# A change to a kernel

A Trainium2 kernel in raw Bass. Each change is traced through the code before it is run; then its result is given, and at the end why.

## The inputs

From the reference program:

~~~python
D_MODEL = 2048
BATCH = 1
SEQ = 512
DEPTH = 1
DEC_BATCH = 8
DEC_SEQ = 1
PAST_LEN = 4096
PAGE_SIZE = 128
MIX_WIDTH = D_MODEL
POOL_WIDTH = D_MODEL // 4
POOL_WINDOWS = (2, 4, 8, 16)
POOL_GROUPS = len(POOL_WINDOWS)
POOL_GROUP_DIM = POOL_WIDTH // POOL_GROUPS
POOL_STATE = max(POOL_WINDOWS) - 1
CONV_WIDTH = D_MODEL // 4
CONV_K = 3
ATT_WIDTH = MIX_WIDTH - POOL_WIDTH - CONV_WIDTH
HEAD_DIM = 128
N_HEADS = ATT_WIDTH // HEAD_DIM
D_FF = ((8 * D_MODEL // 3 + 255) // 256) * 256
FFN_K = 3
QBLOCK = 128
EPS = 1e-6
D_IN = POOL_WIDTH + 3 * CONV_WIDTH + 3 * ATT_WIDTH + N_HEADS
kernel_name = "hybrid_pool_conv_fox_step"
_drawn_inputs = setup_inputs
def setup_inputs(seed: int = 0) -> dict:
    key = jax.random.key(seed)
    ks = jax.random.split(key, 32)
    f32 = jnp.float32
    n_pages = PAST_LEN // PAGE_SIZE
    n_used = DEC_BATCH * n_pages
    n_pool = n_used + max(1, n_used // 4)
    nrm = lambda k, shape: jax.random.normal(k, shape, f32)
    perm = jax.random.permutation(ks[0], n_pool)[:n_used]
    page_table = perm.reshape(DEC_BATCH, n_pages).astype(jnp.int32)
    return {
        "x_prompt": nrm(ks[1], (BATCH, SEQ, D_MODEL)),
        "x_sample": nrm(ks[2], (DEC_BATCH, DEC_SEQ, D_MODEL)),
        "cache_k": nrm(ks[3], (DEPTH, n_pool, PAGE_SIZE, N_HEADS, HEAD_DIM)),
        "cache_v": nrm(ks[4], (DEPTH, n_pool, PAGE_SIZE, N_HEADS, HEAD_DIM)),
        "cache_logf": jax.nn.log_sigmoid(2.5 + nrm(ks[5], (DEPTH, n_pool, PAGE_SIZE, N_HEADS))),
        "state_pool": nrm(ks[6], (DEPTH, DEC_BATCH, POOL_STATE, POOL_WIDTH)),
        "state_conv": nrm(ks[7], (DEPTH, DEC_BATCH, CONV_K - 1, CONV_WIDTH)),
        "state_ffn": nrm(ks[8], (DEPTH, DEC_BATCH, FFN_K - 1, D_FF)),
        "page_table": page_table,
        "norm1_g": 1.0 + 0.05 * nrm(ks[9], (DEPTH, D_MODEL)),
        "w_in": nrm(ks[10], (DEPTH, D_MODEL, D_IN)) * D_MODEL ** -0.5,
        "b_f": jax.random.uniform(ks[11], (DEPTH, N_HEADS), f32, 1.0, 4.0),
        "pool_w": nrm(ks[12], (DEPTH, POOL_GROUPS, POOL_GROUP_DIM, POOL_GROUP_DIM)) * POOL_GROUP_DIM ** -0.5,
        "pool_scale": 1.0 + 0.05 * nrm(ks[13], (DEPTH, POOL_WIDTH)),
        "conv_w": nrm(ks[14], (DEPTH, CONV_K, CONV_WIDTH)) * CONV_K ** -0.5,
        "q_norm_g": 1.0 + 0.05 * nrm(ks[15], (DEPTH, HEAD_DIM)),
        "k_norm_g": 1.0 + 0.05 * nrm(ks[16], (DEPTH, HEAD_DIM)),
        "out_norm_g": 1.0 + 0.05 * nrm(ks[17], (DEPTH, MIX_WIDTH)),
        "w_o": nrm(ks[18], (DEPTH, MIX_WIDTH, D_MODEL)) * MIX_WIDTH ** -0.5,
        "norm2_g": 1.0 + 0.05 * nrm(ks[19], (DEPTH, D_MODEL)),
        "w_up": nrm(ks[20], (DEPTH, D_MODEL, 2 * D_FF)) * D_MODEL ** -0.5,
        "ffn_conv_w": nrm(ks[21], (DEPTH, FFN_K, D_FF)) * FFN_K ** -0.5,
        "ffn_conv_b": 0.02 * nrm(ks[22], (DEPTH, D_FF)),
        "w_down": nrm(ks[23], (DEPTH, D_FF, D_MODEL)) * D_FF ** -0.5,
    }
def setup_inputs(seed=0):
    import zlib
    import numpy as np
    out = dict(_drawn_inputs(seed))
    spreads = {}
    factors = {'pool_scale': 2.98, 'ffn_conv_b': 7.335}
    for name, (base, spread) in spreads.items():
        noise = np.random.default_rng([zlib.crc32(name.encode()), seed]).standard_normal(out[name].shape)
        drawn = base * np.exp(spread * noise) if base else spread * noise
        out[name] = __import__('jax').numpy.asarray(drawn.astype(out[name].dtype))
    for name, factor in factors.items():
        out[name] = (out[name] * factor).astype(out[name].dtype)
    return out
~~~

## The kernel

This version passes the check below. Parts that the changes do not touch are left out, as marked.

~~~python
import concourse.bass as bass
import numpy as np
from concourse import mybir
from contextlib import ExitStack
F32 = mybir.dt.float32
F32R = mybir.dt.float32r
I32 = mybir.dt.int32
ALU = mybir.AluOpType
ACT = mybir.ActivationFunctionType
AX = mybir.AxisListType
P = 128
D_MODEL = 2048
SEQ = 512
DEC = 8
T = SEQ + DEC
# ... lines 16 to 18 left out
PAST = 4096
PAGES = PAST // P
# ... lines 21 to 24 left out
KT = D_MODEL // P
FT = D_FF // P
FG = 4
# ... lines 28 to 36 left out
RING = 4
# ... lines 38 to 41 left out
TAIL = HEAD0 + HEADS * HSTEP
KEY0 = 2
K_RATE = 2
def page_slots():
    keys, values, k_end, v_end = {}, {}, [], []
    for n in range(DEC * PAGES):
        keys.setdefault(KEY0 + n // K_RATE, []).append(n)
    for r in range(DEC):
        k_end.append(KEY0 + (PAGES * (r + 1) - 1) // K_RATE)
    at = 0
    for r in range(DEC):
        at = max(at, k_end[r] + 4)
        done = 0
        while done < PAGES:
            rate = ((2 if at % 2 == 0 else 0) if at < CHUNKS else (2 if at % 3 else 0) if at < k_end[-1] else
                    (4 if at % 2 == 0 else 2))
            take = min(rate, PAGES - done)
            if take:
                values[at] = [r * PAGES + done + i for i in range(take)]
            done += take
            at += 1
        v_end.append(at - 1)
    return keys, values, k_end, v_end
KEYS, VALUES, K_END, V_END = page_slots()
OUT0 = TAIL + 3
OUT_CHUNKS = 32
SLOTS = OUT0 + OUT_CHUNKS
# ... lines 69 to 89 left out
def hybrid_layer_kernel(nc, a, o):
    ctx = ExitStack()
    with ctx:
# ... lines 93 to 104 left out
        kring = r1[:, 0:RING * 1024].rearrange("p (s n) -> p s n", s=RING)
        vring = r1[:, KT * T - RING * 1024:KT * T].rearrange("p (s n) -> p s n", s=RING)
# ... lines 107 to 124 left out
        ptr = sb("ptr", [1, DEC * PAGES], I32)
        pti = sb("pti", [P, 2], I32)
        fraw = sb("fraw", [P, KT, HEADS])
        S = sb("S", [P, PAGES, HEADS])
        pr = sb("pr", [P, PAGES, HEADS])
# ... lines 130 to 193 left out
        w_hi, w_lo, w_used = sems("weight_head_ready weight_rest_ready weight_chunk_used")
# ... lines 195 to 203 left out
        k_loaded = [sem(f"k_page_loaded{j}") for j in range(RING)]
        v_loaded = [sem(f"v_page_loaded{j}") for j in range(RING)]
        k_used, v_used = sems("k_page_used v_page_used")
# ... lines 207 to 209 left out
        c_se, c_mx, c_dg, c_sub, c_p, c_ps = sems(
            "scores_biased page_max_ready sequence_max_diagonal scores_shifted "
            "probs_ready probs_summed")
        o_rows, o_zero = sems("o_rows_ready o_rows_zeroed")
# ... lines 214 to 243 left out
        w_o_v = a["w_o"].rearrange("l (k p) n -> p (l k) n", p=P)
        w_up_v = a["w_up"].rearrange("l (k p) n -> p (l k) n", p=P)
        w_down_v = a["w_down"].rearrange("l (k p) n -> p (l k) n", p=P)
        k_pages = a["cache_k"].rearrange("l g t h d -> (l g) t (h d)")
        v_pages = a["cache_v"].rearrange("l g t h d -> (l g) t (h d)")
        lf_pages = a["cache_logf"].rearrange("l g t h -> (l g) (t h)")
        N_POOL = k_pages.shape[0]
        R_Q, R_IN, R_O, R_F = 0, 4, 20, 28
# ... lines 252 to 291 left out
        at = [0, P, 3 * P, 6 * P, 10 * P]
        probs2 = [auxL[:, at[i]:at[i + 1]] for i in range(4)]
# ... lines 294 to 296 left out
        def head_slot(s):
            return divmod(s - HEAD0, HSTEP) if HEAD0 <= s < TAIL else None
        def pool_slot(s):
            g, j = divmod(s - MIX0, 3)
            return g if j == 0 and 0 <= g < POOL_G else None
        def conv_slot(s):
            g, j = divmod(s - MIX0 - 1, 3)
            return g if j == 0 and 0 <= g < CONV_T else None
        def x2(t):
            if t < 8:
                return xT[:, t, 0:SEQ]
            at = 4096 + (t - 8) * SEQ if t < 14 else (t - 14) * SEQ
            return work[:, at:at + SEQ]
# ... lines 310 to 331 left out
        def _(pool):
# ... lines 333 to 348 left out
            tv = tri.rearrange("p (a c) -> p a c", c=PAGES)
            cst.inc(pool.affine_select(out=tv, in_=tv, compare_op=ALU.is_ge, fill=0.0, base=PAGES - 1,
                                       pattern=[[PAGES, P // PAGES], [0, PAGES]], channel_multiplier=-1))
# ... lines 352 to 360 left out
            sv = sel.rearrange("p (a c) -> p a c", c=PAGES)
            cst.inc(pool.affine_select(out=sv, in_=sv, compare_op=ALU.is_equal, fill=0.0, base=0,
                                       pattern=[[-1, DEC], [0, PAGES]], channel_multiplier=1))
            assert cst.value() == N_CONST + 2, cst.value()
            for c in range(2):
                pool.indirect_dma_start(lf[:, c, :], None, lf_pages,
                                        bass.IndirectOffsetOnAxis(ap=pti[:, c:c + 1], axis=0)).then_inc(e_loaded, 16)
# ... lines 368 to 382 left out
                pool.wait_ge(r_copied, n + 1)
                pool.dma_start(dst, src).then_inc(r_stored, 16)
            pool.wait_ge(z_act, 3)
            for b in range(DEC):
                pool.dma_start(o["ffn_sample"][0, b, 1, :].rearrange("(t n) -> t n", n=P),
                               astrows[:, b, :]).then_inc(states_copied, 16)
            for j in range(2):
                pool.dma_start(o["ffn_prompt"][0, 0, j, :].rearrange("(t n) -> t n", n=P),
                               astrows[:, DEC + j, :]).then_inc(states_copied, 16)
            pool.wait_ge(states_copied, 16 * 13)
            pool.wait_ge(f_stored, 48)
            pool.wait_ge(r_stored, 96)
        @block.sync
        def _(sp):
            sp.dma_start(xr[0:DEC, 3, :], a["x_sample"].rearrange("b t d -> (b t) d")).then_inc(xs_loaded, 16)
            xp = a["x_prompt"].rearrange("b (j p) d -> (b j) p d", p=P)
            for j in range(3):
                sp.dma_start(xr[:, j, :], xp[j]).then_inc(x_loaded[j], 16)
            pv = stg[:, :, :].rearrange("p a b -> p (a b)")
            def rows(lo, n, ap):
                at, row = (0, lo) if lo < P else (lo // P, lo % P)
                sp.dma_start(pv[row:row + n, at * P:(at + 1) * P], ap).then_inc(prow_loaded, 16)
            rows(G1, 16, a["norm1_g"][0].rearrange("(k p) -> k p", p=P))
            rows(G2, 16, a["norm2_g"][0].rearrange("(k p) -> k p", p=P))
            rows(GO, 16, a["out_norm_g"][0].rearrange("(k p) -> k p", p=P))
            rows(PS, 4, a["pool_scale"][0].rearrange("(k p) -> k p", p=P))
            for j in range(3):
                rows(CW + 4 * j, 4, a["conv_w"][0, j].rearrange("(k p) -> k p", p=P))
            rows(QG, 1, a["q_norm_g"])
            rows(KG, 1, a["k_norm_g"])
            for j in range(2):
                rows(P + j * FT, FT, a["ffn_conv_w"][0, j].rearrange("(k p) -> k p", p=P))
            rows(2 * P, FT, a["ffn_conv_w"][0, 2].rearrange("(k p) -> k p", p=P))
            rows(2 * P + FT, FT, a["ffn_conv_b"][0].rearrange("(k p) -> k p", p=P))
            sp.dma_start(bf[:, :], a["b_f"].rearrange("l h -> h l"),
                         allow_slow_non_contiguous=True).then_inc(small_loaded, 16)
            sp.dma_start(ptr[:, :], a["page_table"].rearrange("(o b) g -> o (b g)", o=1)).then_inc(small_loaded, 16)
            sp.dma_start(pti[:, :], a["page_table"].rearrange("(c b) g -> (b g) c", c=2),
                         allow_slow_non_contiguous=True).then_inc(small_loaded, 16)
            sp.dma_start(qg8, a["q_norm_g"].broadcast_to([DEC, HD])).then_inc(small_loaded, 16)
            sp.wait_ge(x_full, 1)
            sp.dma_start(xr[:, 3, :], xp[3]).then_inc(x_loaded[3], 16)
            sp.dma_start(fraw[:, :, :], w_in_v[:, :, T_F * P:T_F * P + HEADS]).then_inc(f_loaded, 16)
            def load_raw(n, slot, source, col, k=KT, width=2 * P):
                if n >= 2:
                    sp.wait_ge(w_lo, n * 4 - 4)
                if R_O + 2 <= n <= R_F + 1:
                    sp.wait_ge(ws_full, n - R_O - 1)
                sp.dma_start(wraw[:, slot, :].rearrange("p (k n) -> p k n", k=k),
                             source[:, :, bass.ds(col, width)]).then_inc(w_loaded[slot], 16)
            for n in range(2):
                load_raw(n, n, w_in_v, (T_Q + 4 + 2 * n) * P)
# ... lines 435 to 442 stand in the diff
            sp.wait_ge(small_loaded, 64)
            load_raw(2, 0, w_in_v, (T_Q + 4) * P)
            sp.wait_ge(q_step, Q_DONE)
            sp.dma_start(scrq, qrows).then_inc(q_stored, 16)
            sp.wait_ge(n_lo, KT)
            sp.wait_ge(x_spilled, 16)
            def load_q(r):
                if r >= 2:
                    sp.wait_ge(k_used, (r - 1) * PAGES + PRIME)
                sp.dma_start(qcur[r % 2], scrq[r:r + 1, :].broadcast_to([P, HEADS * HD])).then_inc(q_loaded[r % 2], 16)
            def weights(s):
                n, late = divmod(s + 7, 4)
                if late == 0 and 3 <= n < R_O:
                    t = 2 * n
                    load_raw(n, n % 2, w_in_v, tile_at(t) * P)
            sp.wait_ge(q_stored, 16)
            load_q(0)
            load_q(1)
            for s in range(KEY0, SLOTS):
                weights(s)
                for r in range(2, DEC):
                    if s == K_END[r - 1] - 4:
                        load_q(r)
                if s in (HEAD0 + 14, HEAD0 + 18):
                    m = (s - HEAD0 - 14) // 4
                    if m == 0:
                        sp.wait_ge(r_stored, 96)
# ... lines 470 to 480 stand in the diff
                    sp.dma_start(xT[:, 0:8, 0:SEQ], res[:, 0:8, 0:SEQ]).then_inc(res_loaded, 16)
                    sp.dma_start(work[:, 4096:7168].rearrange("p (k t) -> p k t", k=6),
                                 res[:, 8:14, 0:SEQ]).then_inc(res_loaded, 16)
                    sp.dma_start(xS, res[:, :, SEQ:T]).then_inc(res_loaded, 16)
                if s == OUT0 + 1:
                    sp.wait_ge(x_lo, KT)
# ... lines 487 to 497 stand in the diff
                sp.wait_ge(v_used, DEC * PAGES + i + 1)
                sp.dma_start(vring[:, i, :], w_o_v[:, 10 + i // 2, 1024 * (i % 2):1024 * (i % 2 + 1)])\
                   .then_inc(v_loaded[i], 16)
            sp.wait_ge(w_lo, 4 * R_F)
            sp.wait_ge(ws_full, 8)
            sp.dma_start(wraw[:, 1, :].rearrange("p (k n) -> p k n", k=2), out_rows(8)).then_inc(w_loaded[1], 16)
            sp.wait_ge(v_used, DEC * PAGES + PRIME)
            sp.dma_start(strows, a["state_ffn"].rearrange("l b j (t n) -> t (l b j) n", n=P)).then_inc(g_states, 16)
            sp.wait_ge(w_lo, 4 * R_F + 4)
            sp.dma_start(wraw[:, 0, :].rearrange("p (k n) -> p k n", k=2), out_rows(12)).then_inc(w_loaded[0], 16)
            sp.wait_ge(y_norm, Y_O1)
            sp.dma_start(wraw[:, 1, :].rearrange("p (k n) -> p k n", k=2), out_rows(14)).then_inc(w_loaded[1], 16)
            sp.wait_ge(x2_ready, KT + 1)
            sp.dma_start(xT[:, 8:14, 0:SEQ], work[:, 4096:7168].rearrange("p (k t) -> p k t", k=6)).then_inc(x2_moved, 16)
            sp.dma_start(xT[:, 14:16, 0:SEQ], work[:, 0:2 * SEQ].rearrange("p (k t) -> p k t", k=2)).then_inc(x2_moved, 16)
            sp.wait_ge(y_norm, Y_O3)
            load_raw(R_F + 1, 1, w_up_v, D_FF)
            def down(i, n, slot, m):
                sp.wait_ge(w_lo, n * 4 - 4)
                rows_ = w_down_v[:, bass.ds(i * FG, FG), 1024 * m:1024 * (m + 1)]
                sp.dma_start(wraw[:, slot, :].rearrange("p (k n) -> p k n", k=FG), rows_).then_inc(w_loaded[slot], 16)
            def ffn_body(i, more):
                n = i * 6 + R_F
                load_raw(n + 2, 0, w_up_v, i * (FG * P) + 2 * P)
                load_raw(n + 3, 1, w_up_v, i * (FG * P) + (D_FF + 2 * P))
                if more:
                    load_raw(n + 4, 0, w_up_v, i * (FG * P) + FG * P)
                    down(i, n + 5, 1, 0)
                    down(i, n + 6, 0, 1)
                    load_raw(n + 7, 1, w_up_v, i * (FG * P) + (FG * P + D_FF))
                else:
                    down(i, n + 4, 0, 0)
                    down(i, n + 5, 1, 1)
            for i in range(GROUPS - 1):
                ffn_body(i, True)
            ffn_body(GROUPS - 1, False)
            yp = o["y_prompt"].rearrange("b (j p) d -> p (b j) d", p=P)
            for q in range(4):
                n = OUT_BLOCKS * (q + 1)
                sp.wait_ge(z_rows, (n + 1) // 2)
                sp.wait_ge(z_rows_act, n // 2)
                sp.dma_start(yp[:, :, q * 512:(q + 1) * 512], orow[:, q]).then_inc(z_stored, 16)
            sp.dma_start(o["y_sample"].rearrange("b t d -> (b t) d"), srow).then_inc(z_stored, 16)
            sp.wait_ge(z_stored, 80)
        norm_groups = [(0, KT, G1, D_MODEL), (0, KT, G2, D_MODEL)]
        norm_first = [0, 16]
        mix_groups = [(0, 4, 512), (4, 8, 512), (8, 16, 1024)]
        @block.tensor
        def _(pe):
            def mm(out, lhsT, rhs, start=True, stop=True):
                return pe.matmul(out, lhsT, rhs, start=start, stop=stop)
            def tr(out, in_, n):
                return pe.transpose(out, in_, ident[0:n, 0:n])
            pe.sem_inc(w_used, 4)
            pe.sem_inc(v_used, PRIME)
# ... lines 553 to 559 left out
            for i in range(16):
                j, g = divmod(i, 4)
# ... lines 562 to 615 left out
                return last
            def first_tiles(g, t, normed, us, before=None):
                for u in us:
                    pe.wait_ge(acc_free[u], t)
                for kt in range(KT):
                    half = kt // 8
                    if before is not None:
                        before(kt)
                    pe.wait_ge(n_lo, normed + kt + 1)
                    if kt % 8 == 0:
                        pe.wait_ge(w_lo, g + 2 * us[-1] + half + 1)
                    for u in us:
                        last = products(2 * u + half, u, kt)
                        if u == 0 and kt == 7:
                            last.then_inc(w_used, 1)
                last.then_inc(w_used, 2 * len(us) - 1)
            def chunk(g, c, t, u, half):
                if half == 0:
                    pe.wait_ge(acc_free[u % 2], t)
                pe.wait_ge(w_lo, g + (c + 1))
                for k in range(8):
                    last = products(c % 4, u % 2, 8 * half + k)
                last.then_inc(w_used, 1)
            def tile(t):
                for half in range(2):
                    chunk(0, 2 * t + half, t // 2 + 1, t, half)
            def biases_full(ns):
                pe.wait_ge(e_bias, 1)
                for i in ns:
                    if i >= 2:
                        pe.wait_ge(e_kept, i - 1)
                    for n in range(4):
                        c, h = divmod(4 * i + n, HEADS)
                        last = tr(ps[:, 4 + i % 2, n * P:(n + 1) * P], lfE[:, c, h, :], P)
                    last.then_inc(e_full, 1)
            first_tiles(0, 1, 0, (0,), f_part)
            def logf_columns():
                pe.wait_ge(f_cum, 1)
                for j in range(4):
                    tr(ps[:, 4, j * HEADS:(j + 1) * HEADS], lgv[:, j * P:(j + 1) * P], HEADS)
                tr(ps[0:DEC, 4, 64:72], lgv[:, SEQ:T], HEADS).then_inc(f_cols, 1)
            def tails():
                pe.wait_ge(f_kept, 2)
                pe.wait_ge(e_scan, 1)
                pe.wait_ge(const_ready, N_CONST + 2)
                for c in range(2):
                    mm(ps[:, 5, c * HEADS:(c + 1) * HEADS], tri[:, :], Pc[:, c, 1024 - HEADS:1024], True, False)
                    last = mm(ps[:, 5, c * HEADS:(c + 1) * HEADS], sel[:, c * P:(c + 1) * P], lfS[:, :], False, True)
                last.then_inc(e_tail, 1)
            def value_page(r, p):
                pe.wait_ge(v_loaded[p % RING], r * (16 * PAGES // RING) + 16 * (p // RING + 1))
                for c in range(2):
                    lane = 32 * (2 * (p % 2) + c)
# ... lines 669 to 674 stand in the diff
                if MISC_N[s] > 1:
                    pe.wait_ge(m_read, MISC_N[s] - 1)
                if s - 1 in K_LAST:
                    pe.wait_ge(c_mx, K_LAST[s - 1] + 1)
                    last = tr(ps[0:HEADS, 7, 0:P], mx8[:, :], P)
                if s - 2 in K_LAST:
                    pe.wait_ge(c_dg, K_LAST[s - 2] + 1)
                    last = mm(ps[:, 7, P:P + HEADS], ones[0:HEADS, :], diag[:, :])
                if s - 4 in K_LAST:
                    pe.wait_ge(c_ps, K_LAST[s - 4] + 1)
                    last = mm(ps[:, 7, 136:144], ones[:, :], ps8[:, :])
                if s - 1 in V_LAST:
                    pe.wait_ge(o_rows, V_LAST[s - 1] + 1)
                    for h in range(HEADS):
                        last = mm(ps[:, 7, 144 + h:145 + h], osb[:, (h % 4) * P:(h % 4 + 1) * P], quad[:, h:h + 1])
                last.then_inc(m_written, 1)
            def states():
                for b in range(2):
                    pe.wait_ge(acc_free[b], CHUNKS // 4 + 1)
                pe.wait_ge(p_states, 48)
                for g in range(POOL_G):
                    tr(ps[:, 0, g * 120:(g + 1) * 120], strow[:, g * P:(g + 1) * P], 120)
                    last = tr(ps[:, 1, g * 16:(g + 1) * 16], cstrow[:, g * P:(g + 1) * P], 16)
                last.then_inc(p_tr, 1)
                pe.wait_ge(s_sq, 1)
                mm(ps[:, 6, 0:64], ones[:, :], sm[:, :, :].rearrange("p h b -> p (h b)")).then_inc(s_sum, 1)
            def sample_rows(n):
                src = ((lambda h: kSn[:, h, :]), (lambda h: projS[:, T_V + h, :]))[n]
                if n == 0:
                    pe.wait_ge(s_pd, 1)
                    mm(ps[:, 6, 64:128], ones[:, :], t3p).then_inc(s_sc, 1)
                    pe.wait_ge(p_stT, 2)
                else:
                    pe.wait_ge(r_copied, 1)
                for h in range(HEADS):
                    last = tr(ps[0:DEC, h // 4, (h % 4) * P:(h % 4 + 1) * P], src(h), P)
                last.then_inc(r_full, 1)
            def state_rows(n):
                if n == 0:
                    pe.wait_ge(r_copied, 2)
                    for g in range(POOL_G):
                        last = tr(ps[0:POOL_STATE, 0, g * P:(g + 1) * P], ub[:, g, 528 - POOL_STATE:528], P)
                    last.then_inc(r_full, 1)
                    for g in range(POOL_G):
                        last = tr(ps[0:DEC, 1, g * P:(g + 1) * P], projS[:, T_U + g, :], P)
                    last.then_inc(r_full, 1)
                else:
                    pe.wait_ge(r_copied, 4)
                    pe.wait_ge(v_done, CONV_T)
                    for j in range(CONV_T):
                        last = tr(ps[0:2, 0, j * P:(j + 1) * P], zl4[:, 2 * j:2 * j + 2], P)
                    last.then_inc(r_full, 1)
                    for j in range(CONV_T):
                        last = tr(ps[0:DEC, 1, j * P:(j + 1) * P], zs4[:, DEC * j:DEC * (j + 1)], P)
                    last.then_inc(r_full, 1)
            def pool_mix(g):
                pe.wait_ge(p_pooled, g + 1)
                if g:
                    pe.wait_ge(p_y, 2 * g)
                mm(ps[:, 2, :], poolw[:, g, :], pooled[:, 0:SEQ])
                mm(ps[:, 3, 0:DEC], poolw[:, g, :], pooled[:, SEQ:T]).then_inc(p_mm, 1)
            def rows_of(h, n):
                if n == 0:
                    pe.wait_ge(h_loaded[h % 2], 16 * (h // 2 + 1))
                    if h == 0:
                        pe.wait_ge(r_copied, 6)
                        pe.wait_ge(p_y, 2 * POOL_G)
                pe.wait_ge(h_rowsC, 2 * h + n)
                for j in range(4):
                    last = tr(ps[:, 3, j * P:(j + 1) * P], qkv[h % 2][:, 2 - n, j * P:(j + 1) * P], P)
                last.then_inc(h_rowsF, 1)
            def head(h, stage):
                b = h % 2
                if stage == 0:
                    rows_of(h, 0)
                if stage == 1:
                    pe.wait_ge(h_sq, h + 1)
                    if h:
                        pe.wait_ge(h_done, h)
                        pe.wait_ge(h_pC, 4 * h)
                    else:
                        pe.wait_ge(s_pd, 2)
                    mm(ps[:, 6, :], ones[:, :], sqs[b][:, 0, :])
                    mm(ps[:, 2, :], ones[:, :], sqs[b][:, 1, :]).then_inc(h_sum, 1)
                if stage == 2:
                    pe.wait_ge(h_cm, h + 1)
                    pe.wait_ge(h_ln, h + 1)
                    for i in range(4):
                        s = scores_ps(i)
                        mm(s, ones[0:HEADS, :], cmh[:, 0:(i + 1) * P], True, False)
                        last = mm(s[:, i * P:(i + 1) * P], ident[:, :], cmask[:, :], False, False)
                    last.then_inc(h_bias, 1)
                if stage == 3:
                    pe.wait_ge(h_qk, h + 1)
                    for i in range(4):
                        last = mm(scores_ps(i), qkv[b][:, 0, i * P:(i + 1) * P], qkv[b][:, 1, 0:(i + 1) * P], False, True)
                    last.then_inc(h_S, 1)
                    rows_of(h, 1)
                if stage == 5:
                    pe.wait_ge(h_pn, h + 1)
                    pe.wait_ge(h_e, h + 1)
                    for i in range(4):
                        for k in range(i + 1):
                            last = tr(scores_ps(i)[:, k * P:(k + 1) * P], probs2[i][:, k * P:(k + 1) * P], P)
                        last.then_inc(h_pT, 1)
                if stage == 6:
                    pe.wait_ge(h_pC, 4 * h + 4)
                    pe.wait_ge(h_rowsC, 2 * h + 2)
# ... lines 783 to 789 stand in the diff
                    pe.wait_ge(acc_free[u], CHUNKS // 4 + 1 + t // 2)
                if c == 2:
                    pe.wait_ge(x_rb, 3)
                pe.wait_ge(w_lo, CHUNKS + c + 1)
                for k in range(8):
                    kt = 8 * half + k
                    if c < 2:
                        pe.wait_ge(x_lo, kt + 1)
                    block_h = wh[:, c % 4, k * P:(k + 1) * P]
                    block_l = wl[:, c % 4, k * P:(k + 1) * P]
# ... lines 800 to 806 stand in the diff
                    pe.wait_ge(ws_kept, n)
                else:
                    pe.wait_ge(y_norm, Y_N)
                for k in range(8):
                    lane = 32 * (k % 4)
                    last = mm(ps[lane:lane + DEC, 5, 0:256], gS[:, k * DEC:(k + 1) * DEC],
                              wraw[:, n % 2, 256 * k:256 * (k + 1)], k < 4, k >= 4)
                last.then_inc(ws_full, 1)
            def sample_out_columns(n):
                pe.wait_ge(ws_kept, n + 1)
                for j in range(2):
                    at = (2 * n + j) * DEC
                    last = mm(ps[:, 6, at:at + DEC], wtmp[:, j * P:(j + 1) * P], lane8[:, :])
                last.then_inc(ws_tr, 1)
            def sample_out_attention(k0, rows):
                for k in (k0, k0 + 1):
                    for c in range(4):
                        last = mm(ps[32 * c:32 * c + DEC, 5, :], gS[:, k * DEC:(k + 1) * DEC], rows(k - k0, c),
                                  k == 8, k == KT - 1)
                return last
            def mix_totals(gs):
                for g in gs:
                    lo, hi, _ = mix_groups[g]
                    if g < 2:
                        pe.wait_ge(x_sum, 8)
                    else:
# ... lines 833 to 843 stand in the diff
                        sample_out_columns(c // 4)
                if s == 3:
                    logf_columns()
                if s == 7:
                    tails()
                if s == 9:
                    biases_full((0, 1))
                if s == 10:
                    biases_full((2, 3))
                if s == 16:
                    pe.wait_ge(q_step, QO_SQ)
                    mm(ps[:, 6, 0:64], ones[:, :], sm[:, :, :].rearrange("p h b -> p (h b)")).then_inc(q_step, 1)
                if s == CHUNKS:
                    states()
                if s in (CHUNKS + 2, CHUNKS + 3):
                    sample_rows(s - CHUNKS - 2)
                if s in (MIX0 + 5, MIX0 + 11):
                    state_rows((s - MIX0 - 5) // 6)
# ... lines 862 to 867 stand in the diff
                    mix_totals((0, 1))
                    pe.wait_ge(y_norm, Y_SQ)
                    pe.wait_ge(h_rowsC, 2 * HEADS)
                    mm(ps[:, 3, 0:64], ones[:, :], sqS[:, 0:64]).then_inc(y_norm, 1)
                if s == TAIL + 1:
                    mix_totals((2,))
# ... lines 874 to 888 stand in the diff
            norm(1)
            def first_ffn_tiles(g):
                def between(u, kt):
                    if (u, kt) == (0, 1):
                        pe.wait_ge(y_norm, YA_N)
                        pe.wait_ge(ws_kept, 8)
                        pe.wait_ge(w_loaded[1], 16 * (R_O // 2 + 6))
                        sample_out_attention(8, lambda k, c: wraw[:, 1, 2048 * k + 512 * c:2048 * k + 512 * (c + 1)])
                        for i in range(RING):
                            pe.wait_ge(v_loaded[i], 16 * (DEC * PAGES // RING + 1))
                        sample_out_attention(10, lambda k, c: vring[:, 2 * k + c // 2, 512 * (c % 2):512 * (c % 2 + 1)])\
                            .then_inc(y_norm, 1)
                    if (u, kt) == (0, 5):
                        pe.wait_ge(w_loaded[0], 16 * (R_F // 2 + 3))
                        sample_out_attention(12, lambda k, c: wraw[:, 0, 2048 * k + 512 * c:2048 * k + 512 * (c + 1)])\
                            .then_inc(y_norm, 1)
                    if (u, kt) == (0, 10):
                        pe.wait_ge(w_loaded[1], 16 * (R_O // 2 + 7))
                        sample_out_attention(14, lambda k, c: wraw[:, 1, 2048 * k + 512 * c:2048 * k + 512 * (c + 1)])\
                            .then_inc(y_norm, 1)
                    if (u, kt) == (0, 13):
                        pe.wait_ge(y_norm, Y_OUT)
                        for t in range(KT):
                            last = mm(ps[:, 7, 256 + t * DEC:256 + (t + 1) * DEC], osb[:, (t % 4) * P:(t % 4 + 1) * P],
                                      ident[:, 32 * (t // 4):32 * (t // 4) + DEC])
                        last.then_inc(y_norm, 1)
                    if (u, kt) == (1, 0):
                        pe.wait_ge(y_norm, Y2_SQ)
                        mm(ps[:, 3, 0:P], ones[:, :], sqS).then_inc(y_norm, 1)
                        pe.wait_ge(g_states, 16)
                        for s in range(2 * DEC):
                            last = tr(ps[:, 6 + s // 11, (s % 11) * FT:(s % 11 + 1) * FT], strows[:, s, :], FT)
                        last.then_inc(g_tr, 1)
                for b in range(2):
                    if b:
                        pe.wait_ge(y_norm, Y2_LO)
                    for u in range(2):
                        if b == 0:
                            pe.wait_ge(acc_free[u], T_FF // 2 + 1)
                            pe.wait_ge(w_lo, g + 2 * u + 2)
                        for kt in range(KT):
                            if b == 0:
                                between(u, kt)
                                if u == 0:
                                    pe.wait_ge(n_lo, KT + kt + 1)
                            c, k = divmod(kt, 8)
                            block_h = wh[:, 2 * u + c, k * P:(k + 1) * P]
                            block_l = wl[:, 2 * u + c, k * P:(k + 1) * P]
                            for w, x in ((block_h, xh), (block_h, xl), (block_l, xh)):
                                last = mm(ps[:, 2 * u + b, 0:HALF], w, x[:, kt, b * HALF:(b + 1) * HALF],
                                          kt == 0 and w is block_h and x is xh, kt == KT - 1 and w is block_l)
                            if b and k == 7:
                                last.then_inc(w_used, 1)
            def up(i, c0, us):
                for u in us:
                    for half in range(2):
                        chunk(i * 24 + 4 * R_F, c0 + 2 * u + half, i * 12 + (T_FF // 2 + u // 2 + 1), u, half)
            def down(i, c0, t0, after=None):
                g = i * 24 + 4 * R_F
                for c in range(8):
# ... lines 949 to 951 left out
                    for m in range(2):
                        pe.wait_ge(acc_free[m], i * 12 + (t0 + c + 1))
                        for k in range(FG):
                            at = k * 256 + m * P
                            block_h = wh[:, c % 4, at:at + P]
                            block_l = wl[:, c % 4, at:at + P]
# ... lines 958 to 961 left out
                        last.then_inc(g_half if m == 0 else w_used, 1)
# ... lines 963 to 975 left out
            first_ffn_tiles(4 * R_F)
# ... lines 977 to 989 left out
        def _(act):
# ... lines 991 to 998 left out
            for i in range(0, 16, 2):
                j, g = divmod(i, 4)
# ... lines 1001 to 1003 left out
            def square(t, dst):
                act.activation(dst, xT[:, bass.ds(t, 1), :], ACT.Square).then_inc(n_sq, 1)
# ... lines 1006 to 1044 left out
            def raw_chunk(c, down):
# ... lines 1046 to 1048 left out
                m, half = divmod(q, 2)
# ... lines 1050 to 1052 left out
            def head(g, c, down=False):
                if c % 4 == 0:
                    n = g // 4 + c // 4
                    late = 0 if n <= R_F else (n % 2) + 1
                    act.wait_ge(w_loaded[n % 2], 16 * (n // 2 + 2 + late))
                act.wait_ge(w_used, g + (c + 1))
# ... lines 1059 to 1074 left out
            def move_tile(t):
                s = t % 2
                act.wait_ge(w_used, 4 + 2 * t + 2)
# ... lines 1078 to 1099 left out
            def load_mixers():
                act.wait_ge(w_used, 4 + CHUNKS)
# ... lines 1102 to 1194 left out
            for s in range(SLOTS):
# ... lines 1196 to 1205 left out
                for n in {9: (0, 1), 10: (2, 3)}.get(s, ()):
                    act.wait_ge(e_full, n + 1)
                    c, h = divmod(4 * n, HEADS)
# ... lines 1209 to 1257 left out
                if s >= OUT0:
                    c = s - OUT0
# ... lines 1260 to 1277 left out
                if s in V_LAST:
                    r = V_LAST[s]
                    act.wait_ge(v_used, (r + 1) * PAGES + PRIME)
                    if r:
                        act.wait_ge(m_written, MISC_N[V_END[r - 1] + 1])
                    copy(osb, ps[:, 4, :]).then_inc(o_rows, 1)
                if s - 3 in K_LAST:
                    r = K_LAST[s - 3]
                    act.wait_ge(c_sub, r + 1)
                    probs = Eb[:, r * PAGES:(r + 1) * PAGES, :]
                    act.activation(probs, probs, ACT.Exp).then_inc(c_p, 1)
# ... lines 1289 to 1301 left out
            def ffn(i, us, first_down):
                g = i * 24 + 4 * R_F
                for u in us:
                    for c in (2 * u, 2 * u + 1):
                        head(g, 4 + c, down=first_down is not None and 4 + c >= first_down)
                    act.wait_ge(w_used, g + (4 + 2 * u + 2))
                    pair, gate, n = u // 4, (u // 2) % 2, u % 2
                    if not gate:
                        act.wait_ge(g_cv, i * 4 + (2 * pair + n + 1))
                        act.activation(abuf[:, n, 2:2 + T].rearrange("p (c t) -> p c t", c=2),
                                       ps[:, 2 * n:2 * n + 2, 0:HALF], ACT.Copy).then_inc(acc_free[n], 1)
                    else:
                        tile = 2 * pair + n
# ... lines 1315 to 1337 left out
        def _(dve):
# ... lines 1339 to 1343 left out
            dve.sem_inc(k_used, PRIME)
# ... lines 1345 to 1353 left out
            for i in range(1, 16, 2):
                j, g = divmod(i, 4)
# ... lines 1356 to 1395 left out
            def raw_chunk(c, down):
# ... lines 1397 to 1399 left out
                m, half = divmod(q, 2)
# ... lines 1401 to 1459 left out
            def value_lanes():
# ... lines 1461 to 1464 left out
                dve.memset(ps[:, 4:6, :], 0.0).then_inc(o_zero, 1)
# ... lines 1466 to 1473 left out
            def key_page(r, p):
                dve.wait_ge(k_loaded[p % RING], r * (16 * PAGES // RING) + 16 * (p // RING + 1))
                dve.wait_ge(k_used, r * PAGES + (p + PRIME))
                if p == 0:
                    dve.wait_ge(q_loaded[r % 2], 16 * (r // 2 + 1))
                for h in range(HEADS):
                    last = dve.tensor_tensor_reduce(
                        out=junk[:, h * HD:(h + 1) * HD], in0=kring[:, p % RING, h * HD:(h + 1) * HD],
                        in1=qcur[r % 2][:, h * HD:(h + 1) * HD], scale=SCALE, scalar=0.0, op0=ALU.mult, op1=ALU.add,
                        accum_out=S[:, p, h:h + 1])
                last.then_inc(k_used, 1)
            def softmax(s):
                if s - 1 in K_LAST:
                    r = K_LAST[s - 1]
                    dve.wait_ge(k_used, r * PAGES + (PAGES + PRIME))
                    scored = Eb[:, r * PAGES:(r + 1) * PAGES, :]
# ... lines 1490 to 1511 left out
                if s - 3 in K_LAST:
                    r = K_LAST[s - 3]
                    scored = Eb[:, r * PAGES:(r + 1) * PAGES, :]
                    tt(scored, scored, maxall[:, r:r + 1, :].broadcast_to([P, PAGES, HEADS]),
                       ALU.subtract).then_inc(c_sub, 1)
                if s - 4 in K_LAST:
                    r = K_LAST[s - 4]
                    dve.wait_ge(c_p, r + 1)
                    dve.tensor_reduce(ps8[:, :], Eb[:, r * PAGES:(r + 1) * PAGES, :].rearrange("p g h -> p h g"), AX.X, ALU.add).then_inc(c_ps, 1)
# ... lines 1521 to 1536 left out
            def pool_part(g):
                if g == 0:
                    dve.wait_ge(w_used, 4 + CHUNKS)
# ... lines 1540 to 1660 left out
            def out_tile(t):
                u = t % 2
                dve.wait_ge(w_used, 4 + CHUNKS + 2 * t + 2)
# ... lines 1664 to 1669 left out
            for s in range(SLOTS):
# ... lines 1671 to 1679 left out
                kp = [divmod(n, PAGES) for n in KEYS.get(s, [])]
# ... lines 1681 to 1685 left out
                if kp:
                    key_page(*kp[0])
# ... lines 1688 to 1718 left out
                if s >= OUT0:
                    c = s - OUT0
# ... lines 1721 to 1732 left out
                for n in kp[1:]:
# ... lines 1734 to 1756 left out
            def conv(i, tile, n, u):
                dve.wait_ge(acc_free[n], i * 12 + (T_FF // 2 + u // 2 + 2))
                A = abuf[:, n, :]
                at = tile % FG
                w = [fcur[:, j, at:at + 1] for j in range(3)]
                old = stcur.rearrange("p (b j) f -> p b j f", j=2)[:, :, :, at]
                dve.tensor_copy(ast[:, 0:DEC, bass.ds(i * 4 + tile, 1)], A[:, 514:522].unsqueeze(2))
                dve.tensor_copy(ast[:, DEC:DEC + 2, bass.ds(i * 4 + tile, 1)], A[:, 512:514].unsqueeze(2)).then_inc(g_kept, 1)
# ... lines 1765 to 1775 left out
            def group_constants(i):
                dve.tensor_copy(fcur, fw[:, :, bass.ds(i * FG, FG)])
                dve.tensor_copy(stcur, stfT[:, :, bass.ds(i * FG, FG)]).then_inc(g_cur, 1)
                dve.wait_ge(g_cur, i + 2)
            def ffn(i, us, first_down):
                g = i * 24 + 4 * R_F
                for u in us:
                    for c in (2 * u, 2 * u + 1):
                        weight_rest(g, 4 + c, down=first_down is not None and 4 + c >= first_down)
                    pair, gate, n = u // 4, (u // 2) % 2, u % 2
                    tile = 2 * pair + n
# ... lines 1787 to 1790 left out
                    else:
                        dve.wait_ge(w_used, g + (4 + 2 * u + 2))
# ... lines 1793 to 1801 left out
                for c in range(8 if first_down is not None else 0):
                    for m in range(2):
                        dve.wait_ge(*((g_half, i * 8 + (c + 1)) if m == 0 else (w_used, g + (4 + first_down + c + 1))))
# ... lines 1805 to 1842 left out
~~~

## The check

Each version is built for the chip and then run in the instruction-level simulator with its race detector on. The run must end, and the outputs must be finite and agree with the reference within bounds. A version can fail by a data race, a semaphore race, a deadlock, NaN or inf, wrong values, a read of memory that it has not written, or a refusal by the build. The simulator fills memory that was never written with NaN and refuses most reads of bytes that still belong to an earlier tile.

## Change 1, to the kernel above

~~~diff
--- before.py
+++ after.py
@@ -435,8 +435,9 @@
             for n in range(2):
                 sp.wait_ge(q_step, Q_E0 + n)
                 load_raw(n, n, w_in_v, (T_Q + 2 * n) * P)
-            def page(ring, pages, loads, used, r, p):
-                g = sp.value_load(ptr[0:1, bass.ds(r * PAGES + p, 1)], min_val=0, max_val=N_POOL - 1)
+            def number(n):
+                return sp.value_load(ptr[0:1, bass.ds(n, 1)], min_val=0, max_val=N_POOL - 1)
+            def page(ring, pages, loads, used, g, r, p):
                 sp.wait_ge(used, r * PAGES + (p + 1))
                 sp.dma_start(ring[:, p % RING, :],
                              pages[bass.ds(g, 1), :, :].rearrange("a p n -> (a p) n")).then_inc(loads[p % RING], 16)
@@ -470,11 +471,6 @@
                         sp.wait_ge(p_y, 2 * POOL_G)
                         sp.wait_ge(v_done, CONV_T)
                     load_raw(R_O + m, m, w_o_v, 2 * m * P)
-                n, late = divmod(s - OUT0 + 7, 4)
-                if late == 0 and 2 <= n < 8:
-                    load_raw(R_O + n, n % 2, w_o_v, 2 * n * P)
-                if s == OUT0 + 25:
-                    load_raw(R_F, 0, w_up_v, 0)
                 if s == TAIL:
                     sp.wait_ge(k_used, DEC * PAGES + PRIME)
                     res = scrx.rearrange("k p t -> p k t")
@@ -487,11 +483,17 @@
                     sp.dma_start(work[:, 0:2 * SEQ].rearrange("p (k t) -> p k t", k=2),
                                  res[:, 14:16, 0:SEQ]).then_inc(res_loaded, 16)
                 kp, vp = KEYS.get(s, []), VALUES.get(s, [])
+                kg, vg = [number(n) for n in kp], [number(n) for n in vp]
                 for i in range(max(len(kp), len(vp))):
                     if i < len(kp):
-                        page(kring, k_pages, k_loaded, k_used, *divmod(kp[i], PAGES))
+                        page(kring, k_pages, k_loaded, k_used, kg[i], *divmod(kp[i], PAGES))
                     if i < len(vp):
-                        page(vring, v_pages, v_loaded, v_used, *divmod(vp[i], PAGES))
+                        page(vring, v_pages, v_loaded, v_used, vg[i], *divmod(vp[i], PAGES))
+                n, late = divmod(s - OUT0 + 7, 4)
+                if late == 0 and 2 <= n < 8:
+                    load_raw(R_O + n, n % 2, w_o_v, 2 * n * P)
+                if s == OUT0 + 25:
+                    load_raw(R_F, 0, w_up_v, 0)
             def out_rows(k):
                 return w_o_v[:, k:k + 2, :]
             for i in range(RING):
@@ -669,6 +671,16 @@
                     last = mm(ps[lane:lane + HEADS, 4, :], Eb[:, r * PAGES + p, :], vring[:, p % RING, c * 512:(c + 1) * 512],
                               p < 2, p >= PAGES - 2)
                 last.then_inc(v_used, 1)
+            def value_pages(pages):
+                for n in pages:
+                    r, p = divmod(n, PAGES)
+                    if p == 0:
+                        pe.wait_ge(c_p, r + 1)
+                        if r:
+                            pe.wait_ge(o_rows, r)
+                        else:
+                            pe.wait_ge(o_zero, 1)
+                    value_page(r, p)
             def misc(s):
                 if s not in MISC_N:
                     return
@@ -783,7 +795,7 @@
                     for k in range(4):
                         last = mm(ps[:, 6, k * P:SEQ], vrow[b][:, k * P:(k + 1) * P], pT[:, k, k * P:SEQ], k == 0, k == 3)
                     last.then_inc(h_O, 1)
-            def out_chunk(c):
+            def out_chunk(c, at, pages):
                 t, half = divmod(c, 2)
                 u = t % 2
                 if half == 0:
@@ -800,7 +812,10 @@
                     for w, x in ((block_h, xh), (block_h, xl), (block_l, xh)):
                         last = mm(ps[:, 2 * u, :], w, x[:, kt, 0:SEQ], kt == 0 and w is block_h and x is xh,
                                   kt == KT - 1 and w is block_l)
-                last.then_inc(w_used, 1)
+                    if k == 7:
+                        last.then_inc(w_used, 1)
+                    if k == at:
+                        value_pages(pages)
             def sample_out(n):
                 pe.wait_ge(w_loaded[n % 2], 16 * ((R_O + n) // 2 + 2))
                 if n:
@@ -833,11 +848,14 @@
                         pe.wait_ge(x_sum, 16)
                     mm(ps[:, g, :], ones[:, :], msum[g]).then_inc(x_tot, 1)
             for s in range(2, SLOTS):
+                late = VALUES.get(s, [])
                 if s < CHUNKS:
                     chunk(0, s, s // 4 + 1, s // 2, s % 2)
                 if s >= OUT0:
                     c = s - OUT0
-                    out_chunk(c)
+                    pair = late[:2]
+                    late = late[2:]
+                    out_chunk(c, 2 if late else 4, pair)
                     if c % 4 == 1:
                         sample_out(c // 4)
                     if c % 4 == 3:
@@ -862,6 +880,9 @@
                 if pool_slot(s - 1) is not None:
                     pool_mix(pool_slot(s - 1))
                 at_head = head_slot(s)
+                if len(late) == 4:
+                    value_pages(late[:2])
+                    late = late[2:]
                 if at_head and at_head[1] != 5:
                     head(*at_head)
                 if s == TAIL:
@@ -874,15 +895,7 @@
                 if s == LAST + 2:
                     pe.wait_ge(y_norm, YA_SQ)
                     mm(ps[:, 3, 64:128], ones[:, :], sqS[:, 64:128]).then_inc(y_norm, 1)
-                for n in VALUES.get(s, []):
-                    r, p = divmod(n, PAGES)
-                    if p == 0:
-                        pe.wait_ge(c_p, r + 1)
-                        if r:
-                            pe.wait_ge(o_rows, r)
-                        else:
-                            pe.wait_ge(o_zero, 1)
-                    value_page(r, p)
+                value_pages(late)
                 if at_head and at_head[1] == 5:
                     head(*at_head)
                 misc(s)
~~~

### Trace

**Step 1. The hunks, in order.**
- SP: `page` loses its inner `value_load`. `number(n)` now reads `ptr[0:1, n]`, and the value arrives as argument `g`.
- SP: the `load_raw` calls for w_o and first w_up leave their place before the pages.
- SP: `kg`, `vg` are read before the slot's pages. The two `load_raw` conditions now follow the pages.
- PE: new `value_pages(pages)` holds the old `c_p`/`o_rows`/`o_zero` waits and calls `value_page` (bank 4, vring, `v_used`).
- PE: `out_chunk(c, at, pages)` attaches `w_used` at `k == 7` and runs pages after `k == at` (banks 0 or 2, plus 4).
- PE slot loop: `late` is split: two pages inside the chunk, or two before `head` when four remain, the rest at the old place.

**Step 2. Which slots carry which pages.** `K_END` is 17, 33, ..., 129. R_O = 20 and the `4*R_O` chunk numbering imply CHUNKS = 80; its defining line is left out. The values then run: r=0 in 22..52; r=1 in 54..83; r=2 in 85..107; r=3 in 109..130; r=4 in 131..141; r=5 in 142..152; r=6 in 153..163; r=7 in 164..174. Four pages occur only from 132 on, at even slots; 130, 152 and 174 have two because `take` is capped. Keys end at 129, so no slot has four values and keys too.

**Step 3. Is every page consumed once, in order?** Before OUT0, two pages: `len(late) == 4` is false and `value_pages(late)` takes both. Four pages: `late[:2]`, then `late[2:]`. From OUT0 on, `pair = late[:2]`; with four, `late` keeps two, whose length is not 4, so they go at the end; with two, `late` is empty; with none, all calls are empty. `at` is 2 or 4, both reached once in `range(8)`. The sequence n, n+1, n+2, n+3 is unchanged, so the counts on `v_used` and the p<2 / p>=30 flags are unchanged.

**Step 4. Page numbers.** `number(n)` with n = r*32+p is the same address as `bass.ds(r * PAGES + p, 1)`. `sp.wait_ge(small_loaded, 64)` precedes the slot loop, covering `ptr`. `kg[i]` and `kp[i]` are parallel lists. At most four numbers per slot are live (2+2, or 0+4), perhaps eight while the lists are replaced. How the builder allocates them is not printed; `value_load` returns a value for each call, and nothing printed forces two to share a register.

**Step 5. Can the SP and PE lock over vring?** PRIME is taken as 4, matching RING. Loading page n waits `v_used >= n+1`, so page n-4 is consumed. Trip 132, pages n..n+3: the last needs n-1, consumed at PE slot 131. Slot 133, pages n+4, n+5: needs n and n+1, now consumed early in PE slot 132. Slot 174: its two pages need pages consumed in slot 173 or before. SP in slot s therefore asks only for PE slots before s, and PE's mid-chunk wait on `v_loaded` in slot s asks for SP pages of slot s.

**Step 6. The moved `load_raw`.** With c = s-OUT0 = 4n-7, `load_raw(R_O+n, ...)` waits `ws_full >= n-1`. That increment is `sample_out(n-2)`, run at c%4 == 1, c = 4(n-2)+1 = 4n-7: the same slot, after `out_chunk(c)`. With pages now inside `out_chunk(c)`, SP waiting there before issuing the pages would have locked. The diff puts the pages first. Trip n=2, c=1: pages, chunk 1, sample_out(0), `ws_full` = 1, load. Trip n=7, c=21: needs 6, from sample_out(5) at c=21. R_F = 28 at c=25: needs 7, from sample_out(6) at c=25. Each closes.

The `w_lo` wait of the same load needs 80+4n-4, meaning chunk 4n-5 split. That needs chunk 4n-9 used, by `act.wait_ge(w_used, g + (c + 1))` with four initial credits: an earlier PE slot. The next slot's pages wait on nothing later. The matmuls of chunk 4n are seven slots on.

**Step 7. Does `x_lo` at OUT0+1 now lock?** SP waits `x_lo >= KT` before that slot's pages; PE chunk 1 now wants those pages after k=2 or 4. Could `x_lo` 16 depend on chunk 1 finishing? Chunk 1 itself waits `x_lo >= kt+1` up to 16 before its `w_used` increment, so a producer dependent on that increment would already be a cycle. Chunk 0's pages come from SP slot OUT0, ahead of this wait.

**Step 8. The `o_rows` wait, now mid-chunk.** Sequences start at 142, 153 and 164; e.g. 153 waits `o_rows >= 6`, from ACT at slot 152, `copy(osb, ps[:, 4, :])`. That copy waits for `v_used` (r+1)*32+PRIME and an older `m_written`. ACT must first get through its slot-152 out part, whose lines are left out. It would lock only if that part needed the chunk of slot 153. The `ffn` form shows `head(g, 4 + c)` against chunk c, a distance of four that asks for the current chunk only. This is the riskiest ordering, but no printed line asks for the next one. For 142 the wait can precede `head`; ACT slot 141 should likewise need only PE slot 141. `c_p` was set at `K_END+3`, 100 for r=5, so it does not hold anything.

**Step 9. PSUM.** The out matmuls go to `ps[:, 2 * u, :]`, banks 0 and 2; the pages go to bank 4. A page's start flag clears only bank 4 in its quadrants, so the interrupted group in bank 0 or 2 keeps its `has_written` bits (the PSUM page of the Trainium skill limits the zero region to the written bank). Lanes 0, 32, 64, 96 keep different quadrants for `p%2` and c. ACT reads bank 4 only after the last page of r, and the next sequence waits on its `o_rows`.

**Step 10. Completion signals.** `last` at k=7 is the same final matmul of the chunk as before, so `w_used` keeps meaning. `last` inside `value_page` is local to that function and cannot capture it. PE matmuls complete in order, so `v_used` from mid-chunk covers the earlier page matmuls, with their reads of vring and their writes to bank 4, as its waiters need. A reader relying on `v_used` to imply a finished chunk: the final `wraw` loads wait `w_lo` and `ws_full >= 8`, and `strows` follows those waits on SP.

**Step 11. Weighing.** No order inversion, lost wait or bank overlap was found. The riskiest new access is the page pair inside `out_chunk`, whose SP loads precede `load_raw` through the paired move, closing the `ws_full` cycle. Left over are ACT's unprinted out-slot lines and register allocation. The forecast is that the version passes.

Verdict before the run: it passes the check (chance of passing: 86 in 100).

### Result

The version passed the check.

## Why change 1 passed

A near version deadlocked:

~~~text
DeadlockException: Deadlock detected!
simulate(): machine quiescent with 42 timeline(s) still parked — deadlock:
  core 0 I-119: parked on SemWait { wait: SyncWait { sync_type: semaphore, id: 249, ant_name: Some("ffn_rows_copied"), wait_mode: sem_ge_imm, wait_value: Some(3), wait_reg: None }, receive_overhead_ns: 8 }
  core 0 I-13577: parked on SemWait { wait: SyncWait { sync_type: semaphore, id: 153, ant_name: Some("v_page_loaded0"), wait_mode: sem_ge_imm, wait_value: Some(784), wait_reg: None }, receive_overhead_ns: 29 }
[cut]
~~~

From that version to this one:

~~~diff
--- before.py
+++ after.py
@@ -472,9 +472,4 @@
                         sp.wait_ge(v_done, CONV_T)
                     load_raw(R_O + m, m, w_o_v, 2 * m * P)
-                n, late = divmod(s - OUT0 + 7, 4)
-                if late == 0 and 2 <= n < 8:
-                    load_raw(R_O + n, n % 2, w_o_v, 2 * n * P)
-                if s == OUT0 + 25:
-                    load_raw(R_F, 0, w_up_v, 0)
                 if s == TAIL:
                     sp.wait_ge(k_used, DEC * PAGES + PRIME)
@@ -495,4 +490,9 @@
                     if i < len(vp):
                         page(vring, v_pages, v_loaded, v_used, vg[i], *divmod(vp[i], PAGES))
+                n, late = divmod(s - OUT0 + 7, 4)
+                if late == 0 and 2 <= n < 8:
+                    load_raw(R_O + n, n % 2, w_o_v, 2 * n * P)
+                if s == OUT0 + 25:
+                    load_raw(R_F, 0, w_up_v, 0)
             def out_rows(k):
                 return w_o_v[:, k:k + 2, :]
~~~

The easiest place to break is SP's order in a slot. `out_chunk` now runs `value_pages(pages)` inside the chunk, before `sample_out(c // 4)`. At c = 1, `load_raw(R_O + 2, ...)` waits `ws_full` >= 22 - 20 - 1 = 1, which only `sample_out(0)` supplies later in that same PE slot. This version issues the slot's pages first, so PE can finish the chunk and run `sample_out(0)`.

The near version had the load first. SP waited for `ws_full`, PE waited for a page behind it, and the cycle closed. Its message fits: `v_page_loaded0` >= 784 equals 6 * 128 + 16, so r = 6, p = 0, page 192, which falls in slot 153. That is OUT0 + 1 if OUT0 is 152, which is inferred, as HEAD0 and HSTEP are left out. The message shows the page wait; that SP is parked on `ws_full` is likely, since the rest is cut.

The remaining loads pair the same way: n = 7 needs 6, from `sample_out(5)` at c = 21, and R_F needs 7, from `sample_out(6)` at c = 25. The rule comes from the code: in-order streams must not wait on each other's later work.

The trace in hindsight. The forecast was right. Step 6 decided it: it named the cycle that pages behind `load_raw` would make, and its counts hold on recount. The page slots in step 2, the `x_lo` argument in step 7 and the bank split in step 9 also hold. CHUNKS = 80 and PRIME = 4 were inferred. Step 8 rested on ACT's left-out output lines and step 4 on unprinted register allocation; the pass settles both for the build and the simulator, and nothing for the chip.

To carry over. When a consumer's wait moves ahead of an increment on its own queue, check that the producer queue issues the awaited load before any wait that needs that increment.
